# A change to a kernel

A Trainium2 kernel in Tile. Each change is traced through the code before it is run; then its result is given, and at the end why.

## The inputs

From the reference program:

~~~python
D_MODEL = 1024
BATCH = 1
SEQ = 256
DEPTH = 2
GRID_W = 64
CTX_LEN = 256
N_MIXERS = 2
N_POOL_GROUPS = 4
POOL_WINDOWS = (2, 4, 8, 16)
POOL_GROUP_DIM = D_MODEL // N_POOL_GROUPS
HEAD_DIM = 128
N_Q_HEADS = D_MODEL // HEAD_DIM
N_KV_HEADS = 2
Q_PER_KV = N_Q_HEADS // N_KV_HEADS
QKV_DIM = (N_Q_HEADS + 2 * N_KV_HEADS) * HEAD_DIM
ROPE_THETA = 10000.0
Q_BLOCK = 128
D_FF = 4 * D_MODEL
N_MOD = 6
EPS = 1e-6
N_POOL_LAYERS = (DEPTH + 1) // 2
N_ATTN_LAYERS = DEPTH // 2
DEPTH_2 = 4
N_MIXERS_2 = 3
HEAD_DIM_2 = 64
PLE_DIM = 256
D_FF_2 = 4 * D_MODEL
NORM_EPS = 1e-6
NEG_INF = -1e30
REL_BUCKETS = 32
REL_MAX_DIST = 128
REL_HEADS = D_MODEL // HEAD_DIM_2
DA_HEADS = D_MODEL // (2 * HEAD_DIM_2)
DA_IN = 3 * D_MODEL
NSA_HEADS = D_MODEL // HEAD_DIM_2
NSA_KV_GROUPS = 4
NSA_GROUP_SIZE = NSA_HEADS // NSA_KV_GROUPS
NSA_CMP_LEN = 32
NSA_CMP_STRIDE = 16
NSA_CMP_HIDDEN = 256
NSA_SEL_LEN = 64
NSA_TOP_N = 16
NSA_WINDOW = 512
NSA_Q_CHUNK = 64
NSA_FORCE_SCORE = 1e4
def setup_inputs(seed=0):
    out = dict(first_inputs(seed))
    for name, value in second_inputs(seed + 1).items():
        if name != "x":
            out[name + "_2"] = value
    return out
def setup_inputs(seed=0):
    import zlib
    import numpy as np
    out = dict(_drawn_inputs(seed))
    spreads = {}
    factors = {'g_q': 8.0, 'g_k': 8.0, 'da_subln_2': 3.255}
    for name, (base, spread) in spreads.items():
        noise = np.random.default_rng([zlib.crc32(name.encode()), seed]).standard_normal(out[name].shape)
        drawn = base * np.exp(spread * noise) if base else spread * noise
        out[name] = __import__('jax').numpy.asarray(drawn.astype(out[name].dtype))
    for name, factor in factors.items():
        out[name] = (out[name] * factor).astype(out[name].dtype)
    return out
~~~

## The kernel

This version passes the check below. Parts that the changes do not touch are left out, as marked.

~~~python
import math
from contextlib import ExitStack
import numpy as np
import concourse.bass as bass
import concourse.tile as tile
from concourse import mybir
from concourse._compat import with_exitstack
F32 = mybir.dt.float32
F32R = mybir.dt.float32r
BF16 = mybir.dt.bfloat16
AF = mybir.ActivationFunctionType
OP = mybir.AluOpType
AX = mybir.AxisListType
PSUM = bass.MemoryType.PSUM
P = 128
D = 1024
# ... lines 17 to 24 stand in the diff
        self.hi, self.lo, self.stream, self.index = hi, lo, stream, index
    def done(self):
        self.stream.done_units.add(self.index)
class Stream:
    def __init__(self, k):
        self.k, self.nc = k, k.nc
# ... lines 31 to 37 stand in the diff
    def add(self, src, units, split=True):
        b = len(self.blocks)
        self.blocks.append((src, split))
        self.open_units[b] = len(units)
# ... lines 42 to 66 stand in the diff
            if b >= RAW_BUFS and self.open_units[b - RAW_BUFS] > 0:
# ... lines 68 to 74 stand in the diff
            self.loaded += 1
    def split_one(self):
        i = self.split
        if i >= len(self.units):
# ... lines 79 to 87 stand in the diff
            return False
        v = self.raw[b]
        if split:
            v = v[:, u[0], u[1]]
            _, a, c = v.shape
            hi = self.k.base.tile([P, 1024], F32R, tag="wh", bufs=W_BUFS, name=f"wh{i}")
            lo = self.k.base.tile([P, 1024], F32R, tag="wl", bufs=W_BUFS, name=f"wl{i}")
            h3 = hi[:, :a * c].rearrange("p (a c) -> p a c", c=c)
            l3 = lo[:, :a * c].rearrange("p (a c) -> p a c", c=c)
# ... lines 97 to 102 stand in the diff
            self.ready[i] = v
        self.split += 1
        return True
    def get(self):
        i = self.cur
        while self.split <= i:
            assert self.split_one(), (i, self.split, self.done_front)
        self.cur += 1
        return self.ready.pop(i)
    def close_whole(self):
        i = self.cur - 1
        self.open_units[self.units[i][0]] -= 1
        self.done_units.add(i)
        self.pump_loads()
# ... lines 117 to 121 left out
def tile_net(ctx: ExitStack, tc: tile.TileContext, A, out, last="all"):
# ... lines 123 to 125 left out
    vec, act, pool_e, pe, sp = nc.vector, nc.scalar, nc.gpsimd, nc.tensor, nc.sync
    ctx.enter_context(tc.manual_schedule())
    base = k.base = ctx.enter_context(tc.tile_pool(name="base", bufs=1))
    psum = ctx.enter_context(tc.tile_pool(name="psum", bufs=1, space=PSUM))
    ws = Stream(k)
    uid = [0]
    def nm(s):
# ... lines 133 to 138 stand in the diff
        def step(self):
            if self.wait > 0:
                self.wait -= 1
                return
            try:
# ... lines 144 to 147 left out
    def start(gen):
        t = Task(gen)
        t.step()
        if t.live:
            bg.append(t)
        return t
    def finish(*tasks):
        for t in tasks:
            while t.live:
                t.wait = 0
                t.step()
            if t in bg:
                bg.remove(t)
    def tick():
        for t in list(bg):
# ... lines 163 to 169 stand in the diff
    def small(pool, cols, tag, bufs):
        return pool.tile([P, cols], F32, tag=tag, bufs=bufs, name=nm(tag))
    def mm3(ps, lh, ll, rh, rl, st, sp_):
        pe.matmul(ps, lh, rh, start=st, stop=False)
        pe.matmul(ps, lh, rl, start=False, stop=False)
        pe.matmul(ps, ll, rh, start=False, stop=sp_)
    cst = base.tile([P, A["consts"].shape[1]], F32, name="cst")
    sp.dma_start(cst, A["consts"])
    ident, tri, selx, selc = (cst[:, i * P:(i + 1) * P] for i in range(4))
# ... lines 179 to 182 left out
    ones = base.tile([P, P], F32, name="ones")
    vec.memset(ones, 1.0)
    mhalf = base.tile([P, 64], F32, name="mhalf")
    pool_e.memset(mhalf, -0.5)
    junk = base.tile([P, 1024], BF16, name="junk")
    def sumsq(dst, src):
        n = src.shape[-1]
        act.activation(junk[:, :n], src, AF.Square, scale=1.0 / 32, accum_out=dst)
    def rpow(dst, src):
        pool_e.tensor_tensor(out=dst, in0=src, in1=mhalf[:, :src.shape[-1]], op=OP.pow)
    X = [base.tile([P, D], F32, name=f"x{t}") for t in range(2)]
# ... lines 194 to 203 stand in the diff
    def plan_sq(w):
        ws.add_rows(w, 0, 4)
        ws.add_rows(w, 512, 4)
    plan_ada(0, range(12))
    plan_mlp(A["w_mlp_in"][0], A["w_mlp_out"][0], after=lambda fb: plan_ada(1, [fb - 1]) if 1 <= fb <= 4 else None)
    ws.add_pairs(wqkv, 1024, 1536, 2)
# ... lines 210 to 213 left out
    for i in range(4):
        if i % 3 == 0:
            w_in, w_out = A["da_w_in_2"][i // 3], A["da_w_out_2"][i // 3]
        elif i == 1:
# ... lines 218 to 220 left out
        if i == 1:
            for c0 in (1536, 1024, 2048):
                ws.add_cols(w_in, c0, c0 + 512, P)
            for j in range(2):
                ws.add_pairs(A["nsa_cmp_w1_2"][0, j], 0, 256, 4)
            ws.add_cols(w_in, 2560, 2608, 48)
            for c0 in (0, 512):
                ws.add_cols(w_in, c0, c0 + 512, P)
        else:
            if i == 2:
                ws.add_cols(w_in, 3072, 3088, 16)
            for r0 in (0, 512):
                ws.add_rows(w_in, r0, 4, 2048, 3072)
# ... lines 234 to 236 left out
        ws.add_rows(A["ple_w_2"][i], 0, 2)
        plan_mlp(A["mlp_w1_2"][i], A["mlp_w2_2"][i])
        plan_sq(A["ple_gate_w_2"][i])
    adas = ExitStack()
    adap = adas.enter_context(tc.tile_pool(name="adap", bufs=1, side="right"))
    blk1 = ExitStack()
    gt2pool = blk1.enter_context(tc.tile_pool(name="gt2pool", bufs=1, side="right"))
# ... lines 244 to 246 left out
    sil = adap.tile([P, 8, 32], F32, name="sil")
# ... lines 248 to 250 left out
    gT2 = base.tile([P, 4, 4, 8], F32, name="gT2")
    epsc = base.tile([P, 1], F32, name="epsc")
    vec.memset(epsc, EPS)
# ... lines 254 to 256 left out
    for t in range(2):
        sp.dma_start(X[t], A["x"][0, t * P:(t + 1) * P, :])
    for t in range(2):
        sp.dma_start(C[t], A["ctx"][0, t * P:(t + 1) * P, :])
    sp.dma_start(bts[0], A["b_ada"][0].rearrange("(b f) -> b f", f=512))
    sp.dma_start(emat, A["emat"])
    XC = X + C
    act.activation(cc[:, 1], cc[:, 0], AF.Tanh, scale=0.5)
    vec.scalar_tensor_tensor(cc[:, 2], cc[:, 1], 1.0, cc[:, 0], op0=OP.add, op1=OP.mult)
# ... lines 266 to 277 stand in the diff
        act.activation(m4, ps, AF.Copy)
        return m4
    def ada_rows(m4, sel):
        ps = bank("acc")
        pe.matmul(ps, sel, m4, start=True, stop=True)
# ... lines 283 to 287 left out
    def gain_row(pool, key, ap1d, tag="gain", bufs=2):
        t = pool.tile([P, D], F32, tag=tag, bufs=bufs, name=nm("gain"))
        sp.dma_start(t, bcast_row(ap1d, D))
        return t
    pre = ExitStack()
    prp = pre.enter_context(tc.tile_pool(name="pre", bufs=1))
# ... lines 294 to 297 left out
    pe.transpose(psg[:, :32], g32, ident[:32, :32])
# ... lines 299 to 302 left out
    pe.transpose(psg[:, :P], g128, ident)
    vec.tensor_copy(gT2.rearrange("p l j c -> p (l j c)"), psg[:, :P])
    ohr = prp.tile([32, 384], F32, name="ohr")
    sp.dma_start(ohr, A["ohr"])
    rel = base.tile([32, 16], F32, name="rel")
# ... lines 308 to 361 left out
    def stats(xt, pool, n=1):
# ... lines 363 to 366 left out
        vec.tensor_scalar(v, m, EPS, None, op0=OP.add)
# ... lines 368 to 376 left out
    for b in range(2):
        m4 = ada(0, 2 + b, ap)
        for s in range(2):
            sl = slice(b * 512, (b + 1) * 512)
# ... lines 381 to 392 left out
    for b in range(2):
        m4 = ada(0, 4 + b, ap)
        for s in range(2):
            sl = slice(b * 512, (b + 1) * 512)
# ... lines 397 to 427 left out
        vec.scalar_tensor_tensor(dst, ps, 1.0, g8.unsqueeze(2).to_broadcast([P, 8, 2]), op0=OP.add, op1=OP.mult)
    scale_col(cols[:, 1], ps_sc, gT1[:, 16:24])
    for b in range(2):
        m4 = ada(0, 10 + b, ap)
        for s in range(2):
            sl = slice(b * 512, (b + 1) * 512)
            vec.tensor_mul(GT2[s][:, sl], ada_rows(m4, (selx, selc)[s]), gpost2[:, sl])
    l0a.close()
    bts.append(adap.tile([12, 512], F32, tag="bt", bufs=1, name="bt1"))
    sp.dma_start(bts[1], A["b_ada"][1].rearrange("(b f) -> b f", f=512))
    def norm_T(xt, mk, hi, lo, tok, sc_col, sh_col, wait=0):
        r = stats(xt, base)
        xn = []
        for hf in range(2):
# ... lines 442 to 444 left out
        if wait:
            yield wait
        for hf in range(2):
# ... lines 448 to 454 left out
            sl = slice(hf * 4, hf * 4 + 4)
# ... lines 456 to 462 left out
    tp_ = tmp.enter_context(tc.tile_pool(name="l0n", bufs=1))
    for t in range(4):
        finish(start(norm_T(XC[t], lambda: tp_.tile([P, 512], F32, tag="n", bufs=6, name=nm("n")), hTh, hTl,
# ... lines 466 to 470 left out
    def act_split(ps, pool, n):
        r = pool.tile([P, 512], F32, tag="relu", bufs=1, name=nm("relu"))
        q = pool.tile([P, 512], F32, tag="sq", bufs=1, name=nm("sq"))
        hi = pool.tile([P, 512], F32R, tag="uh", bufs=n, name=nm("uh"))
        lo = pool.tile([P, 512], F32R, tag="ul", bufs=n, name=nm("ul"))
        act.activation(r, ps, AF.Relu)
        vec.scalar_tensor_tensor(q, ps, 0.0, r, op0=OP.max, op1=OP.mult)
# ... lines 478 to 481 left out
    for fb in range(8):
        U = []
# ... lines 484 to 493 left out
        for t in range(4):
            for hf in range(2):
                ps = bank("acc")
                sl = slice(hf * 512, (hf + 1) * 512)
# ... lines 498 to 522 left out
    l0m.close()
    if last == "l0":
        for t in range(2):
            sp.dma_start(out[0, t * P:(t + 1) * P, :], X[t])
            sp.dma_start(out[0, 256 + t * P:256 + (t + 1) * P, :], C[t])
        blk1.close()
        adas.close()
        return
    main = ctx.enter_context(tc.tile_pool(name="main", bufs=1))
    def w2():
        return main.tile([P, 512], F32, tag="w2", bufs=6, name=nm("w2"))
    def u2(dt=F32):
        return main.tile([P, 512], dt, tag="u", bufs=6, name=nm("u"))
    def xT():
        t = main.tile([P, 2, 8, T], F32R, tag="xT", bufs=2, name=nm("xT"))
        return t[:, 0], t[:, 1]
    TOK = [slice(t * P, (t + 1) * P) for t in range(2)]
    HF = [slice(h * 512, (h + 1) * 512) for h in range(2)]
    def rows_phase(n, lhs, on_tile, lead=LEAD, before=None):
        hi, lo = lhs
        acc, us = {}, []
        def do(t, i):
            if i == 0:
                acc[t] = [bank("acc"), bank("acc")]
            if before:
                before(t, i)
            u = us[i]
            for hf in range(2):
                mm3(acc[t][hf], hi[:, i, TOK[t]], lo[:, i, TOK[t]], u.hi[:, 0, HF[hf]], u.lo[:, 0, HF[hf]], i == 0, i == n - 1)
        tasks = [None, None]
# ... lines 553 to 561 stand in the diff
                tick()
# ... lines 563 to 599 stand in the diff
        for fb in range(8):
# ... lines 601 to 619 stand in the diff
                    if f % 2 == 0:
                        bk = bank("up")
                    for c in range(8):
                        mm3(bk[:, (f % 2) * T:(f % 2 + 1) * T], u.hi[:, c, :], u.lo[:, c, :], hi[:, c, :], lo[:, c, :], c == 0, c == 7)
                        if c == 3:
                            tick()
                    u.done()
                    if f % 2:
                        U.append(usplit(bk))
                    tick()
            def down(t, f, u):
                uh, ul = U[f // 2]
                o = (f % 2) * T + t * P
                if t not in acc:
                    acc[t] = [bank("acc"), bank("acc")]
# ... lines 635 to 641 stand in the diff
                    tick()
                    down(1, f, u)
                    u.done()
                    tick()
            else:
                us = [ws.get() for _ in range(4)]
                for t in range(2):
                    for f in range(4):
# ... lines 650 to 659 stand in the diff
        h, l = u2(F32R), u2(F32R)
        act.activation(r, ps, AF.Relu)
        vec.scalar_tensor_tensor(q, ps, 0.0, r, op0=OP.max, op1=OP.mult)
        act.activation(h, q, AF.Copy)
        vec.tensor_sub(l, q, h.bitcast(F32))
        return h, l
    hx, hc = xT(), xT()
    for t in range(4):
        dst, s = (hx, hc)[t // 2], t // 2
        finish(start(norm_T(XC[t], w2, dst[0], dst[1], TOK[t % 2],
                            lambda c: cols[:, 3, c, s:s + 1], lambda c: cols[:, 2, c, s:s + 1])))
    blk1.close()
    l1 = ExitStack()
    lp = l1.enter_context(tc.tile_pool(name="l1", bufs=1))
# ... lines 674 to 712 left out
    us = [ws.get() for _ in range(4)]
# ... lines 714 to 716 left out
        ps = acc[t]
# ... lines 718 to 730 left out
        tp = bank("tp", (P, 2, P))
# ... lines 732 to 735 left out
        (hi, lo), tt = src4[t]
# ... lines 737 to 749 left out
        for hf in range(2):
# ... lines 751 to 756 left out
        for hf in range(2):
# ... lines 758 to 775 left out
        tp = bank("tp", (P, 4, P))
# ... lines 777 to 787 left out
    def ada1(b):
        m4 = ada(1, b, main_m4)
        sl = HF[b % 2]
# ... lines 791 to 800 left out
        else:
            vec.tensor_mul(GT2l[:, sl], ada_rows(m4, selx), gpost2[:, sl])
    class M4:
        def tile(self, shape, dt, tag, bufs, name):
            return u2()
# ... lines 806 to 809 left out
    at = []
    ab = 4
    for t in range(2):
        finish(qtasks[t])
        for h in range(8):
            at.append(start(attn_task(h, t)))
            tick()
            if h % 2:
                ada1(ab)
                ab += 1
                tick()
    finish(*at)
    xt = xT()
    def chain1(t, ys):
        post(t, ys, GTr, epsc)
        yield 1
# ... lines 826 to 846 stand in the diff
            return
            yield
    ready = mlp(xt, ready, chain2)
    if last == "l1":
        finish(*ready)
        l1.close()
        adas.close()
# ... lines 854 to 860 stand in the diff
    def gain_of(i, j):
        g = b2.tile([P, D], F32, tag="gain", bufs=1, name=nm("gain"))
        sp.dma_start(g, bcast_row(A["norm_g_2"][i, j], D))
        return g
    def bias_pair(p):
        b = b2.tile([P, 2, T], F32, tag="bias", bufs=3, name=nm("bias"))
# ... lines 867 to 881 stand in the diff
        ps = bank(tag, (P, T))
        for c in range(8):
            mm3(ps, u.hi[:, c, :], u.lo[:, c, :], hi[:, c, :], lo[:, c, :], c == 0, c == 7)
            if c == 3:
                tick()
        u.done()
        return ps
    def softmax(s, bias, w, nm4, z4, j):
        for sl, bl, o in ((slice(0, 256), bias[:, 0:256], 1), (slice(256, 384), bias[:, 128:256], 0)) if bias.shape[-1] == T \
                else ((slice(0, 256), bias[:, 0:256], 1), (slice(256, 384), bias[:, 256:384], 0)):
            vec.tensor_tensor_reduce(out=w[:, sl], in0=s[:, sl], in1=bl, scale=-1.0, scalar=3e38, op0=OP.add, op1=OP.min,
                                     accum_out=nm4[:, j + o:j + o + 1])
            act.activation(w[:, sl], w[:, sl], AF.Exp, bias=nm4[:, j + o:j + o + 1], scale=-1.0,
                           accum_out=z4[:, j + o:j + o + 1])
    def scores(qT, kT, rows):
        s = bank("acc", (P, 384))
        pe.matmul(s[:, 0:256], qT[rows, 128:256], kT[rows, 0:256], start=True, stop=True)
        pe.matmul(s[:, 256:384], qT[rows, 0:128], kT[rows, 0:128], start=True, stop=True)
        return s
    def transposed(w, mk):
        tp = bank("tp", (P, 384))
        pe.transpose(tp[:, 0:128], w[:, 256:384], ident)
        pe.transpose(tp[:, 128:256], w[:, 0:128], ident)
        pe.transpose(tp[:, 256:384], w[:, 128:256], ident)
        pt = mk()
        act.activation(pt[:, :384], tp, AF.Copy)
        return pt
# ... lines 909 to 917 stand in the diff
            yield
# ... lines 919 to 932 stand in the diff
        def head(h, qT, kT):
            if h + 2 < 8:
                biases[h + 2] = bias_pair(h + 2)
# ... lines 936 to 954 stand in the diff
            pe.matmul(o[:, 1, :], pt[:, 128:256], v[0], start=True, stop=False)
            pe.matmul(o[:, 1, :], pt[:, 256:384], v[1], start=False, stop=True)
            m = small(pool, 4, "da_m", 4)
            on = w2()
            for t in range(2):
# ... lines 960 to 968 stand in the diff
            g = sg[:, 1, ia:ia + 1]
            act.activation(oT[0][:, h, :], tp, AF.Copy, scale=g)
            vec.scalar_tensor_tensor(oT[1][:, h, :], tp, g, oT[0][:, h, :].bitcast(F32), op0=OP.mult, op1=OP.subtract)
        for h in range(8):
            qk = []
            for R in (Rq, Rb):
                ps = cols_unit(xin[i])
                t_ = pool.tile([P, T], F32, tag="qk", bufs=6, name=nm("qk"))
                vec.tensor_mul(t_, ps, R)
                qk.append(t_)
                tick()
            heads.append(start(head(h, *qk)))
        return oT, heads
    def fox_attn(i, ready, pool):
        bf = pool.tile([P, 16], F32, tag="bf", bufs=1, name="bf")
        sp.dma_start(bf, bcast_row(A["fox_b_f_2"][0], 16))
        fu = ws.get()
        fg = bank("up", (P, 2, 16))
        z = small(pool, 32, "fz", 4).rearrange("p (t h) -> p t h", t=2)
        hi, lo = xin[i]
        def forget(t, j):
            if j:
                return
            for c in range(8):
                mm3(fg[:, t, :], hi[:, c, TOK[t]], lo[:, c, TOK[t]], fu.hi[:, c, :], fu.lo[:, c, :], c == 0, c == 7)
# ... lines 994 to 1001 stand in the diff
        act.activation(e, e, AF.Exp, scale=-1.0)
        act.activation(e, e, AF.Ln, bias=1.0)
        vec.scalar_tensor_tensor(lf, z, 0.0, e, op0=OP.min, op1=OP.subtract)
        c_ps = bank("tp", (P, 2, 16))
        pe.matmul(c_ps[:, 0, :], tri, lf[:, 0, :], start=True, stop=True)
        pe.matmul(c_ps[:, 1, :], ones, lf[:, 0, :], start=True, stop=False)
        pe.matmul(c_ps[:, 1, :], tri, lf[:, 1, :], start=False, stop=True)
        cq = small(pool, 32, "fcq", 1).rearrange("p (t h) -> p t h", t=2)
# ... lines 1010 to 1012 left out
        pe.matmul(ct[:16, 128:256], lf[:, 0, :], ones, start=True, stop=False)
        pe.matmul(ct[:16, 128:256], lf[:, 1, :], tri, start=False, stop=True)
        nct = pool.tile([16, T], F32, tag="nct", bufs=1, name="nct")
        vec.tensor_scalar(nct, ct[:16, :], -1.0, None, op0=OP.mult)
        cd = dram.tile([16, T], F32, name="cd")
        act.dma_start(cd, nct)
        def decay_pair(p):
            b = b2.tile([P, 2, T], F32, tag="bias", bufs=3, name=nm("ck"))
# ... lines 1021 to 1025 left out
        def pair(f, qT, kT):
# ... lines 1027 to 1030 left out
            st = small(pool, 16, "fx_st", 4)
# ... lines 1032 to 1068 left out
    def nsa_attn(i, ready, pool, asc):
        hi, lo = xin[i]
# ... lines 1071 to 1076 left out
        Vs = [u2() for _ in range(2)]
        def put_keys(j, c, ps, Rb):
            for hf in range(2):
                vec.tensor_mul(KD[j][HALF[hf], 2 * c + hf, :], ps[HALF[hf], :], Rb[HALF[hf], :])
                act.dma_start(KD[j][HALF[1 - hf], 2 * c + hf, :], KD[j][HALF[hf], 2 * c + hf, :])
        def put_vals(j, c, ps):
            for t in range(2):
                act.activation(Vs[j][:, t * T + c * P:t * T + (c + 1) * P], ps[:, TOK[t]], AF.Copy, scale=rr[i][t])
        def keys_vals(j, lead):
            us = [ws.get() for _ in range(4)]
            bk = [bank("acc", (P, T)) for _ in range(4)]
            for t in range(2):
                if lead:
                    finish(ready[t])
                for f in range(4):
                    for c in range(8):
                        w, x = (us[f].hi[:, c, :], us[f].lo[:, c, :]), (hi[:, c, TOK[t]], lo[:, c, TOK[t]])
                        a, b = (w, x) if f < 2 else (x, w)
                        mm3(bk[f][:, TOK[t]], *a, *b, c == 0, c == 7)
                    if t:
                        us[f].done()
# ... lines 1098 to 1104 stand in the diff
        Ds = []
        dsc = ExitStack()
        dpool = dsc.enter_context(tc.tile_pool(name="nsad", bufs=1))
        for j in range(2):
            Dt = dpool.tile([P, 4, 18, 16], F32, tag="D", bufs=2, name=nm("D"))
            D3 = Dt.rearrange("p g a b -> p g (a b)")
            pool_e.memset(D3[:, :, 255:288], 0.0)
            for c in range(2):
                ps = cols_unit(xin[i])
                w = w2()[:, :T]
                vec.tensor_mul(w, ps, Rb)
# ... lines 1116 to 1119 left out
                tick()
            Ds.append(Dt)
        bk = keys_vals(1, False)
        for c in range(2):
            put_keys(1, c, bk[c], Rb)
            put_vals(1, c, bk[2 + c])
        gel = []
        for j in range(2):
            xh, xl = [], []
            for a in range(2):
                w = w2()
                vec.tensor_tensor(out=w.rearrange("p (j g n) -> p j g n", j=8, g=4),
                                  in0=Ds[j][:, :, a:a + 16, 0:16:2].rearrange("p g n j -> p j g n"),
                                  in1=peT[:, j, 8 * a:8 * a + 8].unsqueeze(2).unsqueeze(3).to_broadcast([P, 8, 4, 16]), op=OP.add)
                h, l = u2(F32R), u2(F32R)
# ... lines 1135 to 1165 left out
        ps = bank("tp", (P, 64))
        for m in range(2):
            pe.matmul(ps, kd[:, m].rearrange("p u d -> p (u d)"), gel[0][:, m, :], start=m == 0, stop=m == 1)
        kc = pool.tile([P, 64], F32, tag="kc", bufs=1, name="kc")
# ... lines 1170 to 1178 left out
        ps = bank("tp", (P, 4, 64))
# ... lines 1180 to 1185 left out
        ps = bank("up", (P, 2, 48))
# ... lines 1187 to 1191 left out
        act.activation(gts, gts, AF.Tanh, scale=0.5)
        vec.tensor_scalar(gts, gts, 1.0, 0.5, op0=OP.add, op1=OP.mult)
# ... lines 1194 to 1227 left out
        def pair(f, qT):
# ... lines 1229 to 1233 left out
            for c in range(2):
# ... lines 1235 to 1246 left out
                for j in range(2):
                    for sl, o in ((slice(0, 256), 1), (slice(256, 384), 0)):
                        vec.tensor_scalar(W[j][:, sl], W[j][:, sl], st[:, 8 + 2 * j + o:9 + 2 * j + o], None, op0=OP.mult)
                yield 2
                pts.append([transposed(w, u2) for w in W])
                yield 1
            finish(ctask[g])
            o = bank("up", (P, T))
            for c in range(2):
                h4 = (2 * f + c) % 4
                gs = slice(g * 64, (g + 1) * 64)
# ... lines 1258 to 1265 left out
        for f in range(8):
            ps = cols_unit(xin[i])
            t_ = late.tile([P, T], F32, tag="qk", bufs=4, name=nm("qk"))
            vec.tensor_mul(t_, ps, Rq)
            qs.append(t_)
            tick()
            if f % 2:
                ctask[f // 2] = start(compressed(f // 2, qs[f - 1:f + 1]))
                for e in (f - 1, f):
                    if tasks:
                        finish(tasks[-1])
                    tasks.append(start(pair(e, qs[e])))
                    if e < f or f == 7:
# ... lines 1279 to 1288 stand in the diff
            oT, tasks = nsa_attn(i, ready, pool, asc)
        else:
            oT, tasks = fox_attn(i, ready, pool)
        ecol = [small(base, 2, "ecol", 4) for _ in range(2)]
        box = {}
        def chain_mix(t, ys):
# ... lines 1295 to 1328 stand in the diff
            for hf in range(2):
# ... lines 1330 to 1336 stand in the diff
                tick()
        g3 = gain_of(i, 3)
        xr = {}
        def chain_mlp(t, ys):
# ... lines 1341 to 1349 stand in the diff
                w = w2()
                act.activation(w, ys[hf], AF.Tanh, scale=0.5)
                vec.scalar_tensor_tensor(w, w, 1.0, pp[t][:, HF[hf]], op0=OP.add, op1=OP.mult)
                vec.tensor_add(X[t][:, HF[hf]], X[t][:, HF[hf]], w)
# ... lines 1354 to 1369 stand in the diff
        if ready is None:
            return
def _bucket(d):
    n = np.maximum(d, 0)
    nf = np.maximum(n, 1).astype(np.float32)
    large = 16 + (np.log(nf / np.float32(16)) / np.float32(math.log(8)) * np.float32(16)).astype(np.int32)
    return np.where(n < 16, n, np.minimum(large, 31))
def _consts():
# ... lines 1378 to 1394 left out
    ident = np.eye(P, dtype=np.float32)
    tri = np.triu(np.ones((P, P), np.float32))
# ... lines 1397 to 1416 left out
    for g, w in enumerate((2, 4, 8, 16)):
        for i in range(T):
            lo, hi = max(i - w // 2, 0), min(i + w - w // 2, T)
# ... lines 1420 to 1429 left out
    arrays, A = {}, {}
# ... lines 1431 to 1433 left out
        A[name] = nc.dram_tensor(f"in_{name}_dram", a.shape, mybir.dt.from_np(a.dtype), kind="ExternalInput").ap()
    (shape, dtype), = outs
# ... lines 1436 to 1446 left out
~~~

## The check

Each version is built for the chip and then run in the instruction-level simulator with its race detector on. The run must end, and the outputs must be finite and agree with the reference within bounds. A version can fail by a data race, a semaphore race, a deadlock, NaN or inf, wrong values, a read of memory that it has not written, or a refusal by the build. The simulator fills memory that was never written with NaN and refuses most reads of bytes that still belong to an earlier tile. Tile gives a tile its slot at its first write; tiles of one tag take their slots in the order in which the code first writes them, while other ready work may be reordered; a deadlock over slots is found when the kernel is built.

## Change 1, to the kernel above

~~~diff
--- before.py
+++ after.py
@@ -17,8 +17,8 @@
 T = 256
 EPS = 1e-6
 NEG = -1e30
-RAW_BUFS = 3
-W_BUFS = 6
+RAW_BUFS = 4
+W_BUFS = 8
 LEAD = 4
 class Unit:
     def __init__(self, hi, lo, stream, index):
@@ -31,7 +31,8 @@
         self.blocks, self.units = [], []
         self.loaded = self.split = self.cur = 0
         self.done_units = set()
-        self.done_front = 0
+        self.done_front = self.nsplit = 0
+        self.split_ids = []
         self.raw = {}
         self.ready = {}
         self.open_units = {}
@@ -42,25 +43,34 @@
         for u in units:
             self.units.append((b, u, split))
     def add_rows(self, w, r0, n, c0=0, c1=D):
-        src = w[r0:r0 + n * P, c0:c1].rearrange("(k p) f -> p k f", p=P)
-        self.add(src, [(slice(j, j + 1), slice(0, c1 - c0)) for j in range(n)])
+        for r in range(0, n, 2):
+            m = min(2, n - r)
+            src = w[r0 + r * P:r0 + (r + m) * P, c0:c1].rearrange("(k p) f -> p k f", p=P)
+            self.add(src, [(slice(j, j + 1), slice(0, c1 - c0)) for j in range(m)])
     def add_cols(self, w, c0, c1, step):
-        src = w[:, c0:c1].rearrange("(k p) f -> p k f", p=P)
-        n = src.shape[1]
-        self.add(src, [(slice(0, n), slice(f, min(f + step, c1 - c0))) for f in range(0, c1 - c0, step)])
+        for b0 in range(c0, c1, 2 * step):
+            b1 = min(b0 + 2 * step, c1)
+            src = w[:, b0:b1].rearrange("(k p) f -> p k f", p=P)
+            n = src.shape[1]
+            self.add(src, [(slice(0, n), slice(f, min(f + step, b1 - b0))) for f in range(0, b1 - b0, step)])
     def add_cols_inter(self, w, starts, n):
-        at = len(self.units)
-        for c0 in starts:
-            self.add_cols(w, c0, c0 + n, P)
-        m = n // P
-        got = self.units[at:]
-        self.units[at:] = [got[b * m + f] for f in range(m) for b in range(len(starts))]
+        for b0 in range(0, n, 2 * P):
+            at = len(self.units)
+            for c0 in starts:
+                self.add_cols(w, c0 + b0, c0 + b0 + 2 * P, P)
+            got = self.units[at:]
+            self.units[at:] = [got[b * 2 + f] for f in range(2) for b in range(len(starts))]
     def add_pairs(self, w, c0, c1, kstep):
-        src = w[:, c0:c1].rearrange("(k p) f -> p k f", p=P)
-        n = src.shape[1]
-        self.add(src, [(slice(j, j + kstep), slice(0, c1 - c0)) for j in range(0, n, kstep)])
+        n = w.shape[0] // P
+        for k0 in range(0, n, 2 * kstep):
+            src = w[k0 * P:(k0 + 2 * kstep) * P, c0:c1].rearrange("(k p) f -> p k f", p=P)
+            self.add(src, [(slice(j, j + kstep), slice(0, c1 - c0)) for j in (0, kstep)])
     def add_whole(self, src):
         self.add(src, [None], split=False)
+    def ndone(self):
+        while self.done_front < len(self.split_ids) and self.split_ids[self.done_front] in self.done_units:
+            self.done_front += 1
+        return self.done_front
     def pump_loads(self):
         while self.loaded < len(self.blocks):
             b = self.loaded
@@ -68,7 +78,7 @@
                 return
             src, _ = self.blocks[b]
             _, a, c = src.shape
-            t = self.k.base.tile([P, 4096], F32, tag="raw", bufs=RAW_BUFS, name=f"raw{b}")
+            t = self.k.base.tile([P, 2048], F32, tag="raw", bufs=RAW_BUFS, name=f"raw{b}")
             v = t[:, :a * c].rearrange("p (a c) -> p a c", c=c)
             self.nc.sync.dma_start(v, src)
             self.raw[b] = v
@@ -79,9 +89,7 @@
             return False
         b, u, split = self.units[i]
         if split:
-            while self.done_front in self.done_units:
-                self.done_front += 1
-            if i - self.done_front >= W_BUFS:
+            if self.nsplit - self.ndone() >= W_BUFS:
                 return False
         self.pump_loads()
         if b not in self.raw:
@@ -97,6 +105,8 @@
             self.nc.scalar.activation(h3, v, AF.Copy)
             self.nc.vector.tensor_sub(l3, v, h3.bitcast(F32))
             self.ready[i] = Unit(h3, l3, self, i)
+            self.nsplit += 1
+            self.split_ids.append(i)
             self.open_units[b] -= 1
             self.pump_loads()
         else:
@@ -133,6 +143,7 @@
         uid[0] += 1
         return f"{s}_{uid[0]}"
     bg = []
+    hold = [0]
     class Task:
         def __init__(self, gen):
             self.gen, self.wait, self.live = gen, 0, True
@@ -163,7 +174,10 @@
             t.step()
             if not t.live:
                 bg.remove(t)
-        ws.split_one()
+        if hold[0]:
+            hold[0] -= 1
+        else:
+            ws.split_one()
     def bank(tag, shape=(P, 512)):
         bufs = {"acc": 4, "up": 2, "tp": 2}[tag]
         return psum.tile(list(shape), F32, tag=tag, bufs=bufs, name=nm(tag))
@@ -194,10 +208,14 @@
     wqkv, wo = A["w_qkv"][0], A["w_o"][0]
     def plan_ada(i, blocks):
         for b in blocks:
-            ws.add_whole(A["w_ada"][i][:, b * 512:(b + 1) * 512].rearrange("(k p) f -> p k f", p=P))
+            for r in range(2):
+                ws.add_whole(A["w_ada"][i][r * 512:(r + 1) * 512, b * 512:(b + 1) * 512].rearrange("(k p) f -> p k f", p=P))
     def plan_mlp(w1, w2, after=None):
         for fb in range(8):
-            ws.add_cols(w1, fb * 512, fb * 512 + 512, P)
+            if fb or after:
+                ws.add_cols(w1, fb * 512, fb * 512 + 512, P)
+            else:
+                ws.add_pairs(w1, 0, 512, 2)
             ws.add_rows(w2, fb * 512, 4)
             if after:
                 after(fb)
@@ -266,12 +284,13 @@
     vec.memset(sil, 0.0)
     vec.tensor_scalar(sil[:, :, 0:2], cc[:, 2], 0.5, None, op0=OP.mult)
     def ada(i, b, pool):
-        raw = ws.get()
         ps = bank("acc")
         for r in range(2):
+            raw = ws.get()
             for j in range(4):
-                kc = r * 4 + j
-                pe.matmul(ps[32 * j:32 * j + 32, :], sil[:, kc, :], raw[:, kc, :], start=r == 0, stop=r == 1 and j > 0)
+                pe.matmul(ps[32 * j:32 * j + 32, :], sil[:, r * 4 + j, :], raw[:, j, :], start=r == 0, stop=r == 1 and j > 0)
+            if r == 0:
+                ws.close_whole()
         pe.matmul(ps[0:32, :], emat[:, b, :], bts[i], start=False, stop=True)
         ws.close_whole()
         m4 = pool.tile([P, 512], F32, tag="m4", bufs=1, name=nm("m4"))
@@ -553,9 +572,9 @@
         for i in range(n):
             us.append(ws.get())
             do(0, i)
+            tick()
             if i == n - 1:
                 tasks[0] = start(on_tile(0, acc[0]))
-            tick()
             if i >= lead:
                 do(1, i - lead)
                 us[i - lead].done()
@@ -563,37 +582,42 @@
         for i in range(max(n - lead, 0), n):
             do(1, i)
             us[i].done()
-            if i < n - 1:
-                tick()
+            tick()
         tasks[1] = start(on_tile(1, acc[1]))
-        tick()
         return tasks
     def post(t, ys, gain, eps_ap):
         m = small(base, 2, "po_m", 4)
         v = small(base, 1, "po_v", 4)
         r = small(base, 1, "po_r", 4)
+        w = [w2(), w2()]
         for hf in range(2):
             sumsq(m[:, hf:hf + 1], ys[hf])
+            vec.tensor_mul(w[hf], ys[hf], gain[:, HF[hf]])
         vec.scalar_tensor_tensor(v, m[:, 0:1], m[:, 1:2], eps_ap, op0=OP.add, op1=OP.add)
         rpow(r, v)
         for hf in range(2):
-            w = w2()
-            vec.scalar_tensor_tensor(w, ys[hf], r, gain[:, HF[hf]], op0=OP.mult, op1=OP.mult)
-            vec.tensor_add(X[t][:, HF[hf]], X[t][:, HF[hf]], w)
+            vec.scalar_tensor_tensor(X[t][:, HF[hf]], w[hf], r, X[t][:, HF[hf]], op0=OP.mult, op1=OP.add)
     def to_T(t, dst, g8):
         hi, lo = dst
         for hf in range(2):
             ps = bank("tp", (P, 4, P))
             for j in range(4):
                 pe.transpose(ps[:, j, :], X[t][:, (hf * 4 + j) * P:(hf * 4 + j + 1) * P], ident)
-            sl = slice(hf * 4, hf * 4 + 4)
+            hold[0] += 1
             if g8 is None:
-                m = ps
+                sl = slice(hf * 4, hf * 4 + 4)
+                act.activation(hi[:, sl, TOK[t]], ps, AF.Copy)
+                vec.tensor_sub(lo[:, sl, TOK[t]], ps, hi[:, sl, TOK[t]].bitcast(F32))
             else:
-                m = w2().rearrange("p (j t) -> p j t", j=4)
-                vec.tensor_mul(m, ps, g8[:, sl].unsqueeze(2).to_broadcast([P, 4, P]))
-            act.activation(hi[:, sl, TOK[t]], m, AF.Copy)
-            vec.tensor_sub(lo[:, sl, TOK[t]], m, hi[:, sl, TOK[t]].bitcast(F32))
+                for j in range(4):
+                    c = hf * 4 + j
+                    act.activation(hi[:, c, TOK[t]], ps[:, j, :], AF.Copy, scale=g8[:, c:c + 1])
+                for j in range(4):
+                    c = hf * 4 + j
+                    vec.scalar_tensor_tensor(lo[:, c, TOK[t]], ps[:, j, :], g8[:, c:c + 1], hi[:, c, TOK[t]].bitcast(F32),
+                                             op0=OP.mult, op1=OP.subtract)
+            if hf == 0:
+                yield 1
     def mlp(xt, ready, on_tile):
         hi, lo = xt
         acc, tasks = {}, [None, None]
@@ -601,19 +625,33 @@
             U = []
             if fb == 0:
                 us = [ws.get() for _ in range(4)]
-                bk = [bank("up"), bank("up")]
+                U = [(u2(F32R), u2(F32R)) for _ in range(2)]
+                sqs = []
+                def sq_T(t):
+                    tp = bank("tp", (P, 4, P))
+                    for f in range(4):
+                        pe.transpose(tp[:, f, :], sqs[t][:, f * P:(f + 1) * P], ident)
+                    for p2 in range(2):
+                        src = tp[:, 2 * p2:2 * p2 + 2, :]
+                        h, l = (x.rearrange("p (f t) -> p f t", f=2)[:, :, TOK[t]] for x in U[p2])
+                        act.activation(h, src, AF.Copy)
+                        vec.tensor_sub(l, src, h.bitcast(F32))
                 for t in range(2):
                     finish(ready[t])
-                    for f in range(4):
-                        o = (f % 2) * T + t * P
-                        for c in range(8):
-                            mm3(bk[f // 2][:, o:o + P], us[f].hi[:, c, :], us[f].lo[:, c, :], hi[:, c, TOK[t]], lo[:, c, TOK[t]],
-                                c == 0, c == 7)
+                    ps = bank("up")
+                    for n in range(4):
+                        for j in range(2):
+                            c = 2 * n + j
+                            mm3(ps, hi[:, c, TOK[t]], lo[:, c, TOK[t]], us[n].hi[:, j, :], us[n].lo[:, j, :], c == 0, c == 7)
                         if t:
-                            us[f].done()
-                            if f % 2:
-                                U.append(usplit(bk[f // 2]))
+                            us[n].done()
+                        if t and n == 1:
+                            sq_T(0)
                         tick()
+                    r, q = w2(), w2()
+                    act.activation(r, ps, AF.Relu)
+                    vec.scalar_tensor_tensor(q, ps, 0.0, r, op0=OP.max, op1=OP.mult)
+                    sqs.append(q)
             else:
                 for f in range(4):
                     u = ws.get()
@@ -635,7 +673,17 @@
                 for hf in range(2):
                     mm3(acc[t][hf], uh[:, o:o + P], ul[:, o:o + P], u.hi[:, 0, HF[hf]], u.lo[:, 0, HF[hf]],
                         fb == 0 and f == 0, fb == 7 and f == 3)
-            if fb < 7:
+            if fb == 0:
+                us = [ws.get() for _ in range(4)]
+                for t in range(2):
+                    if t:
+                        sq_T(1)
+                    for f in range(4):
+                        down(t, f, us[f])
+                        if t:
+                            us[f].done()
+                        tick()
+            elif fb < 7:
                 for f in range(4):
                     u = ws.get()
                     down(0, f, u)
@@ -650,10 +698,8 @@
                         down(t, f, us[f])
                         if t:
                             us[f].done()
-                        if f < 3:
-                            tick()
+                        tick()
                     tasks[t] = start(on_tile(t, acc[t]))
-                    tick()
         return tasks
     def usplit(ps):
         r, q = w2(), w2()
@@ -826,21 +872,24 @@
         yield from norm_T(X[t], w2, xt[0], xt[1], TOK[t], lambda c: cols[:, 1, c, 0:1], lambda c: cols[:, 0, c, 0:1], wait=3)
     ready = rows_phase(8, oT, chain1)
     rr = [[None, None] for _ in range(4)]
+    rtask = {}
     xin = {}
     def mixer_in(i, t):
         if t == 0:
             xin[i] = xT()
-        to_T(t, xin[i], gT2[:, i, 0])
-        m = small(base, 1, "mi_m", 4)
-        r = small(base, 2, "mi_r", 4)
-        sumsq(m, X[t])
-        vec.tensor_scalar(m, m, EPS, None, op0=OP.add)
-        rpow(r[:, 0:1], m)
-        rr[i][t] = r[:, 0:1]
+        yield from to_T(t, xin[i], gT2[:, i, 0])
+        def rstd():
+            yield 3
+            m = small(base, 1, "mi_m", 4)
+            sumsq(m, X[t])
+            vec.tensor_scalar(m, m, EPS, None, op0=OP.add)
+            rpow(rr[i][t], m)
+        rr[i][t] = small(base, 2, "mi_r", 4)[:, 0:1]
+        rtask[i, t] = start(rstd())
     def chain2(t, ys):
         post(t, ys, GT2l, epsc)
-        yield 3
-        mixer_in(0, t)
+        yield 2
+        yield from mixer_in(0, t)
     if last == "l1":
         def chain2(t, ys):
             post(t, ys, GT2l, epsc)
@@ -854,7 +903,6 @@
         for t in range(2):
             sp.dma_start(out[0, t * P:(t + 1) * P, :], X[t])
         return
-    finish(*ready)
     l1.close()
     adas.close()
     b2 = ctx.enter_context(tc.tile_pool(name="b2", bufs=1))
@@ -867,15 +915,19 @@
         act.dma_start(b, biasd[2 * p:2 * p + 2].rearrange("h p j -> p h j"))
         return b
     def rstd_rows(i, pool):
-        ps = bank("tp", (P, T))
-        for t in range(2):
+        Rb = pool.tile([P, 2, T], F32, tag="Rb", bufs=1, name=nm("Rb"))
+        def task():
+            yield 4
+            finish(rtask[i, 0], rtask[i, 1])
             d = w2()
-            vec.tensor_scalar(d[:, :P], ident, rr[i][t], None, op0=OP.mult)
-            pe.matmul(ps[:, TOK[t]], ones, d[:, :P], start=True, stop=True)
-        Rb = pool.tile([P, 2, T], F32, tag="Rb", bufs=1, name=nm("Rb"))
-        act.activation(Rb[:, 0, :], ps, AF.Copy)
-        act.activation(Rb[:, 1, :], ps, AF.Copy, scale=0.125)
-        return Rb[:, 0, :], Rb[:, 1, :]
+            for t in range(2):
+                vec.tensor_scalar(d[:, TOK[t]], ident, rr[i][t], None, op0=OP.mult)
+            yield 1
+            ps = bank("tp", (P, T))
+            pe.matmul(ps, ones, d[:, :T], start=True, stop=True)
+            act.activation(Rb[:, 0, :], ps, AF.Copy)
+            act.activation(Rb[:, 1, :], ps, AF.Copy, scale=0.125)
+        return Rb[:, 0, :], Rb[:, 1, :], task
     def cols_unit(xt, tag="up"):
         hi, lo = xt
         u = ws.get()
@@ -909,9 +961,10 @@
     def put_oT(oT, f, ps):
         act.activation(oT[0][:, f, :], ps, AF.Copy)
         vec.tensor_sub(oT[1][:, f, :], ps, oT[0][:, f, :].bitcast(F32))
-    def v_phase(i, ready, before=None):
+    def v_phase(i, ready, rows, before=None):
         Vt = [[u2(), u2()] for _ in range(2)]
         def on_tile(t, acc):
+            finish(rtask[i, t])
             for hf in range(2):
                 act.activation(Vt[t][hf], acc[hf], AF.Copy, scale=rr[i][t])
             return
@@ -919,14 +972,18 @@
         def bef(t, j):
             if j == 0:
                 finish(ready[t])
+            if t and not j:
+                rows_task.append(start(rows()))
             if before:
                 before(t, j)
+        rows_task = []
         rows_phase(8, xin[i], on_tile, before=bef)
+        finish(*rows_task)
         return Vt
     HALF = [slice(0, 64), slice(64, 128)]
     def diff_attn(i, ia, ready, pool):
-        Vt = v_phase(i, ready)
-        Rb, Rq = rstd_rows(i, pool)
+        Rb, Rq, rows = rstd_rows(i, pool)
+        Vt = v_phase(i, ready, rows)
         oT = xT()
         heads = []
         biases = {h: bias_pair(h) for h in range(2)}
@@ -936,19 +993,21 @@
             b = biases[h]
             st = small(pool, 16, "da_st", 4)
             W = []
+            yield 1
             for c in range(2):
                 s = scores(qT, kT, HALF[c])
                 w = w2()
                 softmax(s, b[:, c, :], w, st[:, 0:4], st[:, 4:8], 2 * c)
                 W.append(w)
+                yield 1
             vec.reciprocal(st[:, 8:12], st[:, 4:8])
             vec.tensor_scalar(st[:, 10:12], st[:, 10:12], neglam[ia], None, op0=OP.mult)
             for sl, o in ((slice(0, 256), 1), (slice(256, 384), 0)):
                 vec.tensor_scalar(W[0][:, sl], W[0][:, sl], st[:, 8 + o:9 + o], None, op0=OP.mult)
                 vec.scalar_tensor_tensor(W[0][:, sl], W[1][:, sl], st[:, 10 + o:11 + o], W[0][:, sl], op0=OP.mult, op1=OP.add)
-            yield 4
+            yield 2
             pt = transposed(W[0], w2)
-            yield 2
+            yield 1
             o = bank("tp", (P, 2, P))
             v = [Vt[t][h // 4][:, (h % 4) * P:(h % 4 + 1) * P] for t in range(2)]
             pe.matmul(o[:, 0, :], pt[:, 0:128], v[0], start=True, stop=True)
@@ -960,9 +1019,10 @@
                 act.activation(on[:, t * P:(t + 1) * P], o[:, t, :], AF.Square, accum_out=m[:, t:t + 1])
             vec.tensor_scalar(m[:, 0:2], m[:, 0:2], 1.0 / P, EPS, op0=OP.mult, op1=OP.add)
             rpow(m[:, 2:4], m[:, 0:2])
+            yield 1
             for t in range(2):
                 vec.tensor_scalar(on[:, t * P:(t + 1) * P], o[:, t, :], m[:, 2 + t:3 + t], None, op0=OP.mult)
-            yield 2
+            yield 1
             tp = bank("tp", (P, T))
             for t in range(2):
                 pe.transpose(tp[:, TOK[t]], on[:, t * P:(t + 1) * P], ident)
@@ -994,8 +1054,8 @@
             vec.scalar_tensor_tensor(z[:, t, :], fg[:, t, :], rr[i][t], bf, op0=OP.mult, op1=OP.add)
             if t:
                 fu.done()
-        Vt = v_phase(i, ready, before=forget)
-        Rb, Rq = rstd_rows(i, pool)
+        Rb, Rq, rows = rstd_rows(i, pool)
+        Vt = v_phase(i, ready, rows, before=forget)
         e = small(pool, 32, "fz", 4).rearrange("p (t h) -> p t h", t=2)
         lf = small(pool, 32, "fz", 4).rearrange("p (t h) -> p t h", t=2)
         vec.scalar_tensor_tensor(e, z, -1.0, z, op0=OP.mult, op1=OP.max)
@@ -1098,7 +1158,9 @@
                     tick()
             return bk
         bk = keys_vals(0, True)
-        Rb, Rq = rstd_rows(i, pool)
+        Rb, Rq, rows = rstd_rows(i, pool)
+        finish(*ready)
+        finish(start(rows()))
         for c in range(2):
             put_keys(0, c, bk[c], Rb)
             put_vals(0, c, bk[2 + c])
@@ -1279,10 +1341,23 @@
                         finish(tasks[-1])
         return oT, tasks
     def layer(i, ready):
-        finish(ready[0])
-        asc = ExitStack()
+        lay, asc, psc_ = ExitStack(), ExitStack(), ExitStack()
+        lpool = lay.enter_context(tc.tile_pool(name=f"lay{i}", bufs=1))
         pool = asc.enter_context(tc.tile_pool(name=f"mix{i}", bufs=1))
         g1 = gain_of(i, 1)
+        pT = [lpool.tile([P, 512], F32R, tag="pT", bufs=2, name=nm("pT")) for _ in range(2)]
+        def ple_in():
+            pt_ = w2()
+            act.dma_start(pt_.rearrange("p (t f) -> p t f", t=2), A["p_2"][i, 0].rearrange("(t p) f -> p t f", p=P))
+            yield 5
+            tp = bank("tp", (P, 2, T))
+            for c in range(2):
+                for t in range(2):
+                    pe.transpose(tp[:, c, TOK[t]], pt_[:, t * T + c * P:t * T + (c + 1) * P], ident)
+            src = tp.rearrange("p c t -> p (c t)")
+            act.activation(pT[0], src, AF.Copy)
+            vec.tensor_sub(pT[1], src, pT[0].bitcast(F32))
+        ple_task = start(ple_in())
         if i % 3 == 0:
             oT, tasks = diff_attn(i, i // 3, ready, pool)
         elif i == 1:
@@ -1295,34 +1370,29 @@
             post(t, ys, g1, epsc)
             if t == 0:
                 box["xt"] = xT()
-            yield 3
+            yield 2
             if last != f"m{i}":
-                to_T(t, box["xt"], gT2[:, i, 2])
-            m = small(base, 1, "mi_m", 4)
-            sumsq(m, X[t])
-            vec.tensor_scalar(ecol[t][:, 0:1], m, EPS, None, op0=OP.add)
-            vec.scalar_tensor_tensor(ecol[t][:, 1:2], ecol[t][:, 0:1], EPS, ecol[t][:, 0:1], op0=OP.mult, op1=OP.mult)
+                yield from to_T(t, box["xt"], gT2[:, i, 2])
+            def eps_col():
+                yield 3
+                m = small(base, 1, "mi_m", 4)
+                sumsq(m, X[t])
+                vec.tensor_scalar(ecol[t][:, 0:1], m, EPS, None, op0=OP.add)
+                vec.scalar_tensor_tensor(ecol[t][:, 1:2], ecol[t][:, 0:1], EPS, ecol[t][:, 0:1], op0=OP.mult, op1=OP.mult)
+            start(eps_col())
         def before(t, j):
             if t == 0:
                 finish(tasks[j])
         ready = rows_phase(8, oT, chain_mix, before=before)
-        asc.close()
         if last == f"m{i}":
             finish(*ready)
+            asc.close()
             for t in range(2):
                 sp.dma_start(out[0, t * P:(t + 1) * P, :], X[t])
             return None
-        psc_ = ExitStack()
+        asc.close()
         pool = psc_.enter_context(tc.tile_pool(name=f"ple{i}", bufs=1))
-        pt_ = w2()
-        act.dma_start(pt_.rearrange("p (t f) -> p t f", t=2), A["p_2"][i, 0].rearrange("(t p) f -> p t f", p=P))
-        tp = bank("tp", (P, 2, T))
-        for c in range(2):
-            for t in range(2):
-                pe.transpose(tp[:, c, TOK[t]], pt_[:, t * T + c * P:t * T + (c + 1) * P], ident)
-        ph, pl = u2(F32R), u2(F32R)
-        act.activation(ph, tp.rearrange("p c t -> p (c t)"), AF.Copy)
-        vec.tensor_sub(pl, tp.rearrange("p c t -> p (c t)"), ph.bitcast(F32))
+        finish(ple_task)
         pp = [pool.tile([P, D], F32, tag="pp", bufs=2, name=nm("pp")) for _ in range(2)]
         us = [ws.get() for _ in range(2)]
         for t in range(2):
@@ -1330,7 +1400,7 @@
                 ps = bank("up")
                 for c in range(2):
                     o = c * T + t * P
-                    mm3(ps, ph[:, o:o + P], pl[:, o:o + P], us[c].hi[:, 0, HF[hf]], us[c].lo[:, 0, HF[hf]], c == 0, c == 1)
+                    mm3(ps, pT[0][:, o:o + P], pT[1][:, o:o + P], us[c].hi[:, 0, HF[hf]], us[c].lo[:, 0, HF[hf]], c == 0, c == 1)
                     if t and hf:
                         us[c].done()
                 act.activation(pp[t][:, HF[hf]], ps, AF.Copy, scale=0.5)
@@ -1341,9 +1411,8 @@
             post(t, ys, g3, ecol[t][:, 1:2])
             if t == 0:
                 xr[0] = xT()
-            yield 3
-            to_T(t, xr[0], None)
-        finish(*ready)
+            yield 2
+            yield from to_T(t, xr[0], None)
         ready = mlp(box["xt"], ready, chain_mlp)
         def chain_ple(t, ys):
             for hf in range(2):
@@ -1354,16 +1423,16 @@
             if i == 3:
                 sp.dma_start(out[0, t * P:(t + 1) * P, :], X[t])
                 return
-            yield 3
-            mixer_in(i + 1, t)
+            yield 2
+            yield from mixer_in(i + 1, t)
         def before_ple(t, j):
             if j == 0:
                 finish(ready[t])
-        finish(ready[0])
         ready = rows_phase(8, xr[0], chain_ple, before=before_ple)
         if i == 3:
             finish(*ready)
         psc_.close()
+        lay.close()
         return ready
     for i in range(4):
         ready = layer(i, ready)
~~~

### Trace

1. The diff, hunk by hunk.
 - Constants: `RAW_BUFS` 3 to 4, `W_BUFS` 6 to 8. The raw tile shrinks from `[P, 4096]` to `[P, 2048]`.
 - `Stream`: blocks are halved, and split units are counted by `nsplit`, `split_ids` and `ndone()`.
 - `tick`: `hold[0]` can skip a `split_one`.
 - `plan_ada` and `ada`: two whole blocks per ada column block. `plan_mlp` uses row pairs for `fb == 0` when no `after` is given.
 - `rows_phase`: ticks are moved.
 - `post`: the gain multiply comes first, with two `w2` tiles. `to_T` becomes a generator.
 - `mlp` at `fb == 0`: token-major matmul, then transposes by `sq_T`.
 - `mixer_in`: the `rr` computation moves into a delayed task `rstd`, recorded in `rtask`.
 - `rstd_rows` returns a task. `v_phase` takes it and finishes `rtask` in `on_tile`.
 - `diff_attn`: other yields. `fox_attn` and `nsa_attn`: new call order.
 - `layer`: pool `lay{i}` with `pT`, task `ple_in`, delayed `eps_col`.

2. Do the smaller blocks fit the raw tile? `add_rows`: 2 x 1024 = 2048 floats. `add_cols` at step 128: 8 x 256 = 2048. `add_pairs` at kstep 2: 4 x 512 = 2048; at kstep 4 with 256 columns: 8 x 256 = 2048. `plan_ada`: 4 x 512 = 2048. All fit, and each split unit is at most 1024 floats.

3. Space of the stream: raw was 3 x 16 KiB = 48 KiB and is 4 x 8 = 32 KiB. `wh` plus `wl` was 6 x 8 = 48 KiB and is 8 x 8 = 64 KiB. Both sums are 96 KiB. `pT` adds 4 KiB; the pools in omitted lines prevent a total.

4. Can `get()` find its window full? `rows_phase` with lead 4 holds units 0 to 4 at i = 4, five of eight. Fox adds `fu`, released in `forget(1, 0)`, making six. `ada` gets the first half, closes it after its four matmuls, then gets the second; `close_whole` uses `cur - 1`, the half just read. The window holds.

5. `mlp` at `fb == 0`: `add_pairs(w1, 0, 512, 2)` gives four units of two row chunks, and `c = 2 * n + j` meets chunk `us[n].hi[:, j, :]`. `ps` is `[P, 512]`, one bank, with start at c = 0 and stop at c = 7. `sq_T(0)` runs at t = 1, n = 1, after `sqs[0]` was appended; `sq_T(1)` precedes `down(1, ...)`. Each writes its own `TOK[t]` columns of both `U` pairs before they are read. Closed.

6. `to_T` with a gain: ScalarE reads PSUM with a `[P, 1]` scale. VectorE reads one PSUM tensor and one SBUF tensor. The Trainium skill's PSUM page allows a VectorE instruction at most one tensor input from PSUM, and pointer scalars do not count. Legal.

7. `rstd_rows`: `d[:, :T]` holds two scaled identities side by side, and one matmul with `ones` gives both halves. It calls `finish(rtask[i, 0], rtask[i, 1])` first. `tick` iterates `list(bg)` and removes dead tasks; could a nested finish remove a task that is still to be visited? Each `rtask` started earlier, so it stands earlier in the list. No double removal.

8. The moved write of `rr[i][t]`. Before, `mixer_in` issued `rpow(r[:, 0:1], m)` itself, so `finish(ready[t])` covered it. Now `mixer_in` ends with `rr[i][t] = small(base, 2, "mi_r", 4)[:, 0:1]` and `rtask[i, t] = start(rstd())`, and `rstd` begins with `yield 3`. `start` steps once, so only the yield is reached. The writer `rpow(rr[i][t], m)` comes some ticks later, and finishing `ready[t]` no longer implies it.

9. Every reader of `rr`, then:
 - `v_phase.on_tile`: `finish(rtask[i, t])` precedes the Copy. Covered.
 - `rstd_rows.task`: covered by step 7.
 - NSA `put_vals(0, ...)`: follows `finish(*ready)` and `finish(start(rows()))`. Covered.
 - Fox `forget`: `vec.scalar_tensor_tensor(z[:, t, :], fg[:, t, :], rr[i][t], bf, ...)`. The hunk at 994 shows this line directly after the mm3 loop, with no finish of `rtask`.

10. Could enough ticks pass before `forget(0, 0)`? Layer 2 takes the `else` branch, `fox_attn`. Its `ready` comes from layer 1's `rows_phase(8, xr[0], chain_ple, ...)`. `tasks[0]` starts at i = 7, after that trip's moved tick; it runs the visible `post`-like work and stops at `yield 2`. The ticks left are one after `do(1, 3)` at i = 7 and four in the tail loop (i = 4 to 7), five in all. The exact wait rule stands in omitted lines 144 to 147; take the shortest reading, `yield n` resuming on the n-th tick. Tick 2 runs `to_T` hf = 0 and `yield 1`. Tick 3 runs hf = 1 and starts `rstd`, which would resume on tick 6. Any longer reading is later still.

11. Between that point and `forget`: `psc_.close()`, `lay.close()`, `gain_of`, `start(ple_in())`, `ws.get()`, `rstd_rows` and `v_phase` contain no tick. In `rows_phase` trip i = 0 the order is `us.append(ws.get())`, `do(0, 0)`, then `tick()`. `do(0, 0)` calls `bef`, which runs `finish(ready[0])` and then `forget(0, 0)`. `finish` touches `ready[0]` only, not `rtask[2, 0]`. The read of `rr[2][0]` is therefore issued before any instruction writes that tile.

12. The second token: `ready[1]` is started at the end of the previous `rows_phase`. The ticks of trips 0 to 3 plus the one before `do(1, 0)` in trip 4 make five, so `rpow` would again come on tick 6. `bef(1, 0)` starts the rows task, whose first step stops at `yield 4`, before it finishes `rtask`. `forget(1, 0)` then reads `rr[2][1]` unwritten too.

13. Does the framework mend it? Dependencies follow the traced order, so a later `rpow` is ordered after this read rather than before it. The `mi_r` tile has no earlier write, so the operand is either without a slot or another tile's bytes.

14. The other delayed value: `eps_col` yields 3 and is read as `ecol[t][:, 1:2]` in `chain_mlp`, after eight feed-forward blocks with many ticks. `pT` is covered by `finish(ple_task)`. Pool order is `lay`, `asc` closed, `psc_`, `psc_` closed, `lay` closed, which nests.

15. Weighing: the stream, `mlp` and `to_T` changes close. The one definite fault is the Fox gate's read of `rr[2][t]` ahead of its only writer, fixed by the code's own order and not by timing. The forecast is a refused read of a never-written tile; NaN in the output is the less likely form of the same fault.

Verdict before the run: it reads memory that it has not written, or goes out of bounds (chance of passing: 4 in 100).

### Result

The version read memory that it had not written, or went out of bounds.

~~~text
RuntimeError: Attempt to read data for sbuf tensor mi_r_1429_13607 (id: 1912) accessed memory that's potentially conflicting with
  - mi_r_726_6191 (line 185, id: 928)
~~~

## Trying a fix

Steps 9 to 13 found it. `mi_r_1429_13607` (id 1912) is `rr[2][0]`, the fifth `mi_r` tile over four buffers; its bytes still belong to the first, `mi_r_726_6191` (id 928). `forget` must finish `rtask[i, t]` before its read, for both tokens.

~~~diff
--- before.py
+++ after.py
@@ -1052,4 +1052,5 @@
             for c in range(8):
                 mm3(fg[:, t, :], hi[:, c, TOK[t]], lo[:, c, TOK[t]], fu.hi[:, c, :], fu.lo[:, c, :], c == 0, c == 7)
+            finish(rtask[i, t])
             vec.scalar_tensor_tensor(z[:, t, :], fg[:, t, :], rr[i][t], bf, op0=OP.mult, op1=OP.add)
             if t:
~~~

`bef` finishes `ready[t]` first, so `rtask[i, t]` exists, and finishing it issues `rpow` ahead of the gate's read. `finish` tolerates the later repeats in `on_tile` and the rows task. No tile is added. The other printed readers of `rr` are covered. The remaining risk is a fault in the rest of layer 2 or in layer 3, which the stopped run did not reach; layer 3 repeats the path of layer 0, so a pass is likely. Chance of passing: 88 in 100.

The patched version passed the check.

The run confirms that the gate's read lacked its finish. It does not prove the other hunks one by one, and the patched version was not run on a chip. The patch cures the fault. It gives up part of the delay of `rstd` in layer 2, since `forget` finishes it before `v_phase` goes on. The combine into `z` could instead stand after `v_phase`, before `e` reads `z`.

## Why change 1 failed

The deciding rule is in the section on the check: the simulator refuses most reads of bytes that still belong to an earlier tile, and it refused this one. Before the change, `mixer_in` issued `rpow(r[:, 0:1], m)` itself, so `finish(ready[t])` implied the value. A chip would be harmed (not run): the code places the read before the write, so the forget gates would use an old scale.

The trace in hindsight. Steps 8 to 12 decided it, and their counts of five ticks against a task due on the sixth hold at the shortest reading of `yield`. That reading rests on left-out lines, as step 10 says.

Step 9 is false in "Every reader of `rr`": it lists `put_vals(0, ...)` but not `put_vals(1, c, bk[2 + c])`, which also reads `rr[i][t]` and is covered by the same earlier finishes. Left-out NSA lines were not seen either.

The result settles step 13's "either without a slot or another tile's bytes": it was another tile's bytes.

To carry over. When a value's computation moves from a task's body into a second, delayed task, check that the code issues the write before every read. A reader can finish the new task, or enough ticks can be sure to run it first, as for `eps_col`, which no reader finishes. Finishing the old task alone no longer shows that the value was written.
